# A change to a kernel

A Trainium2 kernel in raw Bass. Each change is traced through the code before it is run; then its result is given, and at the end why.

## The inputs

From the reference program:

~~~python
D_MODEL = 1024
BATCH = 1
SEQ = 512
DEPTH = 1
DEC_BATCH = 8
DEC_SEQ = 1
PAST_LEN = 2048
PAGE_SIZE = 128
HEAD_DIM = 64
GDN_HEADS = 8
FOX_HEADS = 8
GDN_WIDTH = GDN_HEADS * HEAD_DIM
FOX_WIDTH = FOX_HEADS * HEAD_DIM
MIX_WIDTH = GDN_WIDTH + FOX_WIDTH
CONV_WIDTH = 4
GDN_CHUNK = 64
FOX_BLOCK = 128
PROJ_SPLITS = (GDN_WIDTH, GDN_WIDTH, GDN_WIDTH, GDN_WIDTH, GDN_HEADS, GDN_HEADS, FOX_WIDTH, FOX_WIDTH, FOX_WIDTH, FOX_HEADS)
PROJ_WIDTH = 4 * GDN_WIDTH + 2 * GDN_HEADS + 3 * FOX_WIDTH + FOX_HEADS
PEER_HEADS = 8
N_KEYS = 128
N_EXPERTS = N_KEYS * N_KEYS
PEER_TOPK = 16
PEER_DK_HALF = 128
PEER_BLOCK = 256
N_MOD = 6
EPS = 1e-6
kernel_name = 'hymba_gdn_fox_peer_adaln_step'
~~~

The reference program's inputs, by name, type and shape:

~~~text
x_prompt: float32 [1, 512, 1024]
x_sample: float32 [8, 1, 1024]
cache_k: float32 [1, 160, 128, 8, 64]
cache_v: float32 [1, 160, 128, 8, 64]
cache_logf: float32 [1, 160, 128, 8]
state_conv: float32 [1, 8, 3, 1536]
state_delta: float32 [1, 8, 8, 64, 64]
page_table: int32 [8, 16]
c_prompt: float32 [1, 1024]
c_sample: float32 [8, 1024]
w_mod: float32 [1, 1024, 6144]
b_mod: float32 [1, 6144]
w_in: float32 [1, 1024, 3608]
conv_w: float32 [1, 4, 1536]
a_log: float32 [1, 8]
dt_bias: float32 [1, 8]
gdn_norm_w: float32 [1, 64]
fox_fb: float32 [1, 8]
w_out: float32 [1, 1024, 1024]
peer_wq: float32 [1, 1024, 2048]
peer_subkeys: float32 [1, 8, 2, 128, 128]
peer_u: float32 [1, 16384, 1024]
peer_v: float32 [1, 16384, 1024]
final_norm_w: float32 [1024]
~~~

## The kernel

This version passes the check below. Parts that the changes do not touch are left out, as marked.

~~~python
from contextlib import ExitStack
from dataclasses import dataclass
import concourse.bass as bass
from concourse import mybir
F32 = mybir.dt.float32
U32 = mybir.dt.uint32
I32 = mybir.dt.int32
ALU = mybir.AluOpType
ACT = mybir.ActivationFunctionType
AXX = mybir.AxisListType.X
P = 128
D_MODEL, SEQ, NB = 1024, 512, 8
# ... lines 13 to 15 left out
KT = D_MODEL // P
TILES = SEQ // P
# ... lines 18 to 20 left out
NEXP, NKEY, TOPK, PH = 16384, 128, 16, 8
# ... lines 22 to 27 left out
LATE = 1
# ... lines 29 to 44 left out
def hybrid_decoder_step(nc, a, o):
    ctx = ExitStack()
    with ctx:
        sems = {}
        def S(name):
            if name not in sems:
                sems[name] = ctx.enter_context(nc.semaphore(name))
            return sems[name]
        def sb(name, shape, dt=F32):
            return ctx.enter_context(nc.sbuf_tensor(name, shape, dt))
        def dram(name, shape):
            return nc.dram_tensor(name, shape, F32, kind="Internal").ap()
        ident = sb("ident", [P, P])
# ... lines 58 to 69 left out
        R2 = sb("R2", [P, 14700])
        banks = [ctx.enter_context(nc.psum_tensor(f"bank{i}", [P, 512], F32)) for i in range(8)]
        def part(_t, _at, _n, /, **dims):
            v = _t[:, _at:_at + _n]
            if not dims:
                return v
            names = list(dims)
            return v.rearrange(f"row ({' '.join(names)}) -> row {' '.join(names)}", **{k: dims[k] for k in names[1:]})
# ... lines 78 to 80 left out
        FQ = part(R1, 10240, 2048, j=4, t=SEQ)
        FK = part(R1, 12288, 2048, j=4, t=SEQ)
# ... lines 83 to 92 left out
        SST = part(R2, 10760, 1536, n=3, c=512)
        PSC = R2[:, 9224:9224 + CONV]
# ... lines 95 to 104 stand in the diff
        SQ_FIRST = R2[:, 11264:12288]
        TQ, TK, TKB, TQG = (part(R2, 2048 + i * 512, 512, j=4, c=P) for i in range(4))
# ... lines 107 to 139 left out
        SCS = part(R1, 4224, 2048)
# ... lines 141 to 145 left out
        late = Delta("D", R2[:, 3072:3584], R2[:, 2560:3072], G1S[:, 0:512], G1S[:, 512:1024],
# ... lines 147 to 156 left out
        HS2 = part(R2, 12652, 1024)
# ... lines 158 to 177 left out
        FV64, EI64, GT64 = R1[:, 6528:6544], R1[:, 6544:6560], R1[:, 6560:6576]
# ... lines 179 to 181 left out
        DOTS = R1[:, 11888:11896]
# ... lines 183 to 188 left out
        SUMG = R2[:, 11584:11588]
        NMX = R2[:, 11588:11592]
# ... lines 191 to 197 stand in the diff
            return X1[:, t % 2, :] if t < TILES else XS1[0:NB, :]
        IOTA16 = small[:, 847:863]
# ... lines 200 to 242 left out
        def wide(v, n):
            return v.rearrange("p (m o) -> p m o", o=1).to_broadcast([v.shape[0], v.shape[1], n])
        def FOUR(m):
            return m[:, :].rearrange("p (o c) -> p o c", o=1).to_broadcast([P, 4, P])
        def fox_out(j):
# ... lines 248 to 254 stand in the diff
        gt_d = dram("gt_d", [TILES, P, CONV])
        gz_d = dram("gz_d", [TILES, P, WID])
# ... lines 257 to 261 left out
        def take_bank(job, pool):
            n = taken[pool]
            taken[pool] += 1
            size = len(pools[pool])
            b = pools[pool][n % size]
            if n >= size:
                nc.tensor.wait_ge(S(f"bank{b}_free"), n // size)
            job_of[job] = (b, n // size + 1)
            newest[0] = job
            return banks[b]
        def full_bank(eng, job):
            b, use = job_of[job]
            eng.wait_ge(S(f"bank{b}_full"), use)
            return banks[b]
        def job_done(eng, job):
            b, use = job_of[job]
            eng.wait_ge(S(f"bank{b}_full"), use)
        def job_read(eng, job):
            b, use = job_of[job]
            eng.wait_ge(S(f"bank{b}_free"), use)
        def full(job):
            return S(f"bank{job_of[job][0]}_full")
        def free(job):
            return S(f"bank{job_of[job][0]}_free")
# ... lines 286 to 296 left out
        before = [next((m for m in range(n - 1, -1, -1) if slot_of[m] == slot_of[n]), None) for n in range(len(chunks))]
# ... lines 298 to 302 left out
        def ring_ready(eng, name):
            n = chunk_at[name]
            eng.wait_ge(S(f"ring{slot_of[n]}_loaded"), 16 * (slot_of[:n].count(slot_of[n]) + 1))
# ... lines 306 to 312 stand in the diff
        def value_turn(n):
            return 18 + n if n < 16 else FOX_STEPS + (max(0, (n - 16) // 2 - 1) if LATE == 1 else (n - 16) * 7 * LATE // 16)
# ... lines 315 to 319 left out
        for tile in range(1, TILES):
# ... lines 321 to 335 left out
        STEPS = 16
        UNITS = TILES * PH
# ... lines 338 to 365 left out
        SAMPLES = UNITS
        units = list(range(28)) + [SAMPLES] + list(range(28, UNITS))
        steps_ = [(n, s_) for n in units for s_ in range(NB if n == SAMPLES else STEPS)]
        at_step = {step_: g for g, step_ in enumerate(steps_)}
        AHEAD, BEHIND = 3, 2
        events = range(len(steps_) + BEHIND)
        def step_at(e):
            return steps_[e] if 0 <= e < len(steps_) else (None, None)
# ... lines 374 to 379 stand in the diff
            def mm(out, lhsT, rhs, start=True, stop=True, sem=None, **k):
                i = nc.tensor.matmul(out, lhsT, rhs, start=start, stop=stop, **k)
                if sem is not None:
                    i.then_inc(sem, 1)
                return i
            def tr(out, in_, sem=None):
                n = in_.shape[0]
                i = nc.tensor.transpose(out, in_, ident[0:n, 0:n])
                if sem is not None:
                    i.then_inc(sem, 1)
# ... lines 390 to 412 left out
            def mod_spread(j):
                pe.wait_ge(S("mod_row"), 4 * j + 4)
                b = take_bank(("mp", j), "A")
                for g in range(4):
                    mm(b[:, g * P:(g + 1) * P], ident[:, 32 * g:32 * g + 1].to_broadcast([P, P]), MR(j), sem=full(("mp", j)) if g == 3 else None)
                b = take_bank(("ms", j), "A")
                for g in range(4):
                    mm(b[0:NB, g * P:(g + 1) * P], ident[:, 32 * g + 1:32 * g + 9], MR(j), sem=full(("ms", j)) if g == 3 else None)
# ... lines 421 to 443 left out
            def narrow_out(name, w, cols, n_cols):
                b = take_bank(name, "D")
                for t in range(5):
                    n = P if t < 4 else NB
                    for k in range(KT):
                        last = t == 4 and k == KT - 1
# ... lines 450 to 479 left out
            def decay_sums():
# ... lines 481 to 484 left out
                mm(b[:, 32:64], ones[:, :], g32, sem=full("gsum"))
            def forget_rows(i):
                b = take_bank(("frow", i), "D")
                for t in range(i + 1):
                    at = b[0:8, t * P:(t + 1) * P]
                    mm(at, LOGF[:, t, :], upper[:, :] if t == i else lower[:, :], True, t >= i - 1, full(("frow", i)) if t == i else None)
                    for x in range(t + 1, i):
                        mm(at, LOGF[:, x, :], ones[:, :], False, x == i - 1)
# ... lines 493 to 497 left out
            for g, name in enumerate(("gq", "gk", "gv")):
                w = ring_ready(pe, name)
                for j in range(4):
                    cb = g * 4 + j
                    project(("cv", cb), "A", lambda k: w[:, k, j * P:(j + 1) * P], lambda k: HT[:, k, 0:SEQ])
                    if cb >= 2:
                        conv_back(cb - 2)
                samples_out(name, w)
# ... lines 506 to 515 stand in the diff
                    b = take_bank(("tail", q), "D")
                    for j in range(4):
# ... lines 518 to 525 left out
            def head_of(h):
                return slice((h % 2) * HD, (h % 2) * HD + HD), h // 2
            def fox_scores(u):
# ... lines 529 to 539 stand in the diff
                job_read(pe, ("sc", u))
                b = take_bank(("pT", u), "D")
                for k in range(i + 1):
                    tr(b[:, k * P:(k + 1) * P], PR[:, u % 2, k * P:(k + 1) * P], full(("pT", u)) if k == i else None)
            def fox_values(u):
                h, i = divmod(u, 4)
# ... lines 546 to 550 left out
            def forget_sums():
                job_read(pe, ("lp", 0))
                job_read(pe, ("lp", 1))
                for half in range(2):
                    rhs = SLOT2[:, 2112 + half * 512:2112 + half * 512 + 512]
                    b = take_bank(("lsum", half), "D")
                    mm(b[:, :], lower[:, :], rhs, sem=full(("lsum", half)))
                    b = take_bank(("ltot", half), "D")
                    mm(b[:, :], ones[:, :], rhs, sem=full(("ltot", half)))
# ... lines 560 to 563 left out
            def sample_max_spread():
                pe.wait_ge(S("sample_softmax"), 2)
                b = take_bank("smB", "D")
                mm(b[:, 0:64], ones[0:64, :], TDG[0:64, :], sem=full("smB"))
            def sample_sums():
                pe.wait_ge(S("sample_softmax"), 4)
                b = take_bank("ssum", "D")
                mm(b[:, 0:64], ones[:, :], M64, sem=full("ssum"))
# ... lines 572 to 586 left out
            def sample_turn(bb):
                job_read(pe, ("pv", bb))
                b = take_bank(("pt", bb), "D")
                for j in range(4):
                    mm(b[:, j:j + 1], VHEAD[:, bb % 2, j * P:(j + 1) * P], ones[:, 0:1], sem=full(("pt", bb)) if j == 3 else None)
# ... lines 592 to 622 left out
            def decay(i, hb):
                b = take_bank(("dec", i, hb), "D")
                for m, h in enumerate(range(hb, HEADS, 2)):
                    mm(b[:, m * P:(m + 1) * P], G[:, i, h:h + 1].to_broadcast([P, P]), upper[:, :],
                       sem=full(("dec", i, hb)) if m == 3 else None)
# ... lines 628 to 685 left out
            def state_step(i):
                b = take_bank(("dS", i), "D")
                for j in range(4):
                    mm(b[:, j * P:(j + 1) * P], delta(i).kG[:, j * P:(j + 1) * P], delta(i).VN[:, 2 * j:2 * j + 2, :].rearrange("p h d -> p (h d)"),
                       sem=full(("dS", i)) if j == 3 else None)
# ... lines 691 to 701 left out
            def mix_part(t, c, w, ks, last=None):
                n = P if t < 4 else NB
                job = ("wo", c, t)
                if job not in job_of:
                    take_bank(job, "D")
                    first = ks[0]
                else:
                    first = None
                last = last or (last is None and t > 0 and ks[-1] == KT - 1)
# ... lines 711 to 751 left out
            def scores(i, c):
# ... lines 753 to 755 left out
                for j in range(4):
                    mm(b[:, j * P:(j + 1) * P], QT[:, c * 4 + j, 0:P], KEYT[:, c * 4 + j, :], sem=full(("score", i, c)) if j == 3 else None)
                if i == TILES - 1:
                    b = take_bank(("score", 4, c), "D")
                    for j in range(4):
                        mm(b[0:NB, j * P:(j + 1) * P], QT[:, c * 4 + j, P:P + NB], KEYT[:, c * 4 + j, :], sem=full(("score", 4, c)) if j == 3 else None)
# ... lines 762 to 787 left out
            def post_slot(i, kind, c=0, j=0, q=0):
# ... lines 789 to 823 left out
                elif kind == "dS":
# ... lines 825 to 830 stand in the diff
            def value_step(g, n, s_):
                t, h = divmod(n, PH)
                k = n * STEPS + s_
                lo, hi = banks[(t % 2) * 2], banks[(t % 2) * 2 + 1]
                first, last = h == 0 and s_ == 0, h == PH - 1 and s_ == STEPS - 1
                if first and t >= 2:
# ... lines 837 to 841 left out
            def value_pair(g, n, s_):
# ... lines 843 to 845 left out
                first, last = h == 0 and s_ == 0, h == PH - 1 and s_ == STEPS - 2
# ... lines 847 to 864 left out
            for e in events:
                g = e - BEHIND
                n, s_ = step_at(g)
                if n == SAMPLES:
                    sample_step(g, s_)
                elif n is not None and n >= PAIRED * PH:
                    value_step(g, n, s_)
                elif n is not None and g % 2 == 0:
# ... lines 873 to 878 stand in the diff
                    tr(b[:, 0:8], EISF[0:NB, :])
                    tr(b[:, 8:16], GTS[0:NB, :], full("ixT"))
        @block.scalar
        def _(act):
# ... lines 883 to 886 left out
            A(small[:, 0:72], b[:, 0:72], ACT.Copy).then_inc(S("cT_ready"), 1)
# ... lines 888 to 890 left out
            A(small[:, 72:120], b[:, 0:48], ACT.Copy).then_inc(free("cwT"), 1)
            def first_root(t):
                n = P if t < 4 else NB
                act.wait_ge(S("sumsq"), t + 1)
                A(SS[0:n, 5 + t:6 + t], SS[0:n, t:t + 1], ACT.Sqrt, scale=1.0 / D_MODEL, bias=EPSB[0:n, :]).then_inc(S("root"), 1)
            def first_turned(t):
                n = P if t < 4 else NB
                for half in range(2):
                    b = full_bank(act, ("hT", t, half))
                    A(HT[:, half * 4:half * 4 + 4, t * P:t * P + n], b[:, 0:4 * n].rearrange("p (k n) -> p k n", k=4),
                      ACT.Copy).then_inc(S("hT_ready"), 1)
# ... lines 902 to 904 left out
            for j in range(4):
                b = full_bank(act, ("mp", j))
                A(MV[:, j // 2, j % 2 * 512:j % 2 * 512 + 512], b[:, :], ACT.Copy).then_inc(S("mv_in"), 1)
# ... lines 908 to 910 left out
                A(MV[0:NB, 2 + j // 2, j % 2 * 512:j % 2 * 512 + 512], b[0:NB, :], ACT.Copy).then_inc(S("mv_in"), 1)
                act.wait_ge(S("mv_in"), 2 * j + 2)
                act.sem_inc(free(("ms", j)), 1)
            def sample_rows(job, col, func, scale=1.0):
                b = full_bank(act, job)
                for g in range(4):
                    A(PS[0:NB, col + g * P:col + (g + 1) * P], b[32 * g:32 * g + NB, 0:P], func, scale=scale).then_inc(S("sample_cols"), 1)
# ... lines 918 to 921 left out
            for t in range(5):
                first_turned(t)
                if t < 4:
                    first_root(t + 1)
                    b = full_bank(act, ("fv", t))
                    A(VT[:, t, :], b[:, :], ACT.Copy).then_inc(free(("fv", t)), 1)
            sample_rows(("fq", 4), COL_FQ, ACT.Copy, HD ** -0.5)
            sample_rows(("fv", 4), COL_FV, ACT.Copy)
            for name, dst, scale, col in (("fq", FQ, HD ** -0.5, COL_FQ), ("fk", FK, 1.0, COL_FK)):
                if name == "fk":
                    sample_rows((name, 4), col, ACT.Copy, scale)
                for j in range(4):
                    b = full_bank(act, (name, j))
                    A(dst[:, j, :], b[:, :], ACT.Copy, scale=scale).then_inc(S(name + "_ready"), 1)
# ... lines 936 to 942 left out
            for t0, n, tt in ((0, P, 4), (4, NB, 1)):
                v = GW[0:n, t0:t0 + tt, :]
                A(v, v, ACT.Exp, scale=-1.0).then_inc(S("gate_exp"), 1)
# ... lines 946 to 955 left out
            for g, name in enumerate(("gq", "gk", "gv")):
                for j in range(4):
# ... lines 958 to 961 left out
                    A(CACC[:, cb % 2, :], b[:, :], ACT.Copy, scale=CW[:, 3, cb:cb + 1]).then_inc(S("conv_last_tap"), 1)
                    A(TAILI[:, cb, :], b[:, 509:512], ACT.Copy).then_inc(S("tails"), 1)
                    if cb >= 1:
                        conv_silu(cb - 1)
                sample_rows((name, 4), g * 512, ACT.Copy)
                act.sem_inc(S("sample_raw"), 1)
                if g == 1:
                    act.wait_ge(S("gsums"), 1)
# ... lines 970 to 983 stand in the diff
                A(SQ if i else SQ_FIRST, GT[:, i, 0:1024], ACT.Square).then_inc(S("gdn_sq"), 1)
# ... lines 985 to 987 left out
            for u in range(32):
# ... lines 989 to 993 left out
                A(PR[:, u % 2, 0:w], b[:, 0:w], ACT.Exp, bias=NM[:, u:u + 1], accum_out=RS[:, u:u + 1]).then_inc(free(("sc", u)), 1)
# ... lines 995 to 1009 left out
            A(SSM[0:64, 4:5], SSM[0:64, 2:3], ACT.Sqrt, scale=1.0 / HD, bias=EPSB[0:64, :]).then_inc(S("srule_act"), 1)
            def out_turned(i, half):
                n = P if i < 4 else NB
                b = full_bank(act, ("oT", i, half))
                A(HT[:, half * 4:half * 4 + 4, i * P:i * P + n], b[:, 0:4 * n].rearrange("p (k n) -> p k n", k=4),
                  ACT.Copy).then_inc(free(("oT", i, half)), 1)
            def out_roots(i):
                act.wait_ge(S("o_ss"), i + 1)
                A(RQO, RQO, ACT.Sqrt, scale=1.0 / HD, bias=EPSB).then_inc(S("o_root"), 1)
            def pair_turned(i, half):
                d = delta(i)
                for name, dst in ((("kb", d.TKB), ("qG", d.TQG)) if half else (("q", d.TQ), ("k", d.TK))):
                    b = full_bank(act, ("t" + name, i))
                    A(dst, b[:, :].rearrange("p (j c) -> p j c", j=4), ACT.Copy).then_inc(free(("t" + name, i)), 1)
            def decay_exp(i, hb):
                D = delta(i).BATCH[hb][0]
                act.wait_ge(S("exponents"), 2 * i + hb + 1)
                A(D, D, ACT.Exp).then_inc(S("decay_matrix"), 1)
            def solve_out(i, hb, lv):
# ... lines 1029 to 1031 left out
                A(delta(i).BATCH[hb][0], b[:, :].rearrange("p (m c) -> p m c", m=4), ACT.Copy,
                  scale=1.0 if i < LATE else -1.0).then_inc(free(("T", i, hb, lv)), 1)
            def corrected(i, hb, lv, name):
                b = full_bank(act, (name, i, hb, lv))
                A(delta(i).BATCH[hb][3 if name == "X" else 4], b[:, :].rearrange("p (m c) -> p m c", m=4),
                  ACT.Copy).then_inc(free((name, i, hb, lv)), 1)
            def keys_out(i):
                b = full_bank(act, ("wt", i))
                A(delta(i).WT, b[:, :].rearrange("p (j c) -> p j c", j=4), ACT.Copy).then_inc(free(("wt", i)), 1)
            def values_out(i):
                b = full_bank(act, ("vn", i))
                A(delta(i).VN, b[:, :].rearrange("p (h d) -> p h d", h=8), ACT.Copy).then_inc(free(("vn", i)), 1)
# ... lines 1044 to 1062 left out
            def root(name, t):
                n = P if t < 4 else NB
                act.wait_ge(S("sumsq"), nth_norm(name) + 1)
                A(SS[0:n, 5 + t:6 + t], SS[0:n, t:t + 1], ACT.Sqrt, scale=1.0 / D_MODEL, bias=EPSB[0:n, :]).then_inc(S("root"), 1)
            def second_turned(t, half):
# ... lines 1068 to 1070 left out
                A(HT[:, half * 4:half * 4 + 4, t * P:t * P + n], b[:, 0:4 * n].rearrange("p (k n) -> p k n", k=4),
                  ACT.Copy).then_inc(free(("h2T", t, half)), 1)
            def halves(t):
# ... lines 1074 to 1078 left out
                A(H2HIGH[64:P], high, ACT.Copy).then_inc(S("half_rows"), 1)
                A(H2HIGH[0:64], high, ACT.Copy).then_inc(S("half_rows"), 1)
                act.wait_ge(S("half_rows"), 3 * t + 2)
                A(high, low, ACT.Copy).then_inc(S("half_rows"), 1)
            def query_out(i, c, j):
# ... lines 1084 to 1087 left out
                A(QT[:, c * 4 + j, 0:n], b[:, 0:n], ACT.Copy).then_inc(free(("qT", i, c, j)), 1)
            def scores_out(i, c):
                b = full_bank(act, ("score", i, c))
                A(QT[:, c * 4:c * 4 + 4, 0:P], b[:, :].rearrange("p (b n) -> p b n", b=4), ACT.Copy).then_inc(free(("score", i, c)), 1)
                if i == TILES - 1:
                    b = full_bank(act, ("score", 4, c))
                    A(SCS[0:NB, c * 512:(c + 1) * 512], b[0:NB, :], ACT.Copy).then_inc(free(("score", 4, c)), 1)
            out_turned(0, 0)
            out_turned(4, 0)
            act.wait_ge(S("spilled"), 16 * (TILES - LATE))
            root("p0", 0)
            for q in range(4):
                b = full_bank(act, ("key", q))
                A(KEYT[:, q * 4:q * 4 + 4, :], b[:, :].rearrange("p (b n) -> p b n", b=4), ACT.Copy).then_inc(free(("key", q)), 1)
            second_turned(0, 0)
            second_turned(0, 1)
            def gates(n):
                act.wait_ge(S("picked"), n + 1)
                A(GAT[:, n % 4, :], FVS[:, n % 4, :], ACT.Exp, bias=NMX[:, n % 4:n % 4 + 1], accum_out=SUMG[:, n % 4:n % 4 + 1]).then_inc(S("gate_raw"), 1)
            def diagonal(g):
# ... lines 1108 to 1112 left out
                if k >= 4:
                    act.wait_ge(S("v_used"), at_step[divmod(k - 4, STEPS)] + 1)
                dst, ones_ = (DGH, FOLD) if n < PAIRED * PH else (DG, ident[:, :])
                A(dst[:, k % 4, :], ones_, ACT.Copy, scale=AG[:, n % 4, s_:s_ + 1]).then_inc(S("diagonal"), 1)
            def gelu(q):
                n, s_ = steps_[2 * q]
                act.wait_ge(S("dots"), 2 * q + 2)
                if n == SAMPLES:
                    act.wait_ge(S("sample_gates"), 1)
                    A(DOTS[:, s_:s_ + 2], DOTS[:, s_:s_ + 2], ACT.Gelu).then_inc(S("gelu"), 1)
# ... lines 1123 to 1126 left out
                for x in range(s_, s_ + 2):
                    if n == SAMPLES:
                        A(AM[:, 9 * x:9 * x + 1], DOTS[:, x:x + 1], ACT.Copy, scale=GTT[:, x:x + 1]).then_inc(S("weights"), 1)
                    else:
                        gate = (GATS if n < PAIRED * PH else GAT)[:, n % 4, x:x + 1]
                        A(AG[:, n % 4, x:x + 1], AG[:, n % 4, x:x + 1], ACT.Copy, scale=gate).then_inc(S("weights"), 1)
# ... lines 1133 to 1141 left out
            def post_slot(i, kind, c=0, j=0, q=0):
# ... lines 1143 to 1164 left out
                    values_out(i)
                elif kind == "out" and c == 2:
# ... lines 1167 to 1172 stand in the diff
                    halves(n // PH)
                if e % 2 and n is not None:
                    gelu(e // 2)
                if n is not None and n + 1 < UNITS and s_ == 6:
                    gates(n + 1)
                if n is not None and n % PH == 2 and PH < n < SAMPLES and s_ == 9:
# ... lines 1179 to 1181 left out
                if (n, s_) == (25, 6):
                    act.wait_ge(S("sample_picks"), 1)
# ... lines 1184 to 1189 stand in the diff
            V = nc.vector
            count = [0]
# ... lines 1192 to 1200 left out
            V.tensor_tensor(ident[:, :], E, C, ALU.is_equal).then_inc(S("ident_ready"), 1)
# ... lines 1202 to 1218 left out
            def mod_row(j, nth):
# ... lines 1220 to 1222 left out
                else:
                    dve.wait_ge(S(f"bmod{nth % 2}"), 64 * (nth // 2 - 1))
# ... lines 1225 to 1233 left out
            def norm_sum(x, out, ss):
                V.scalar_tensor_tensor(out, x, 1.0, x, ALU.mult, ALU.mult, accum_out=ss[0]).then_inc(S("sumsq"), 1)
# ... lines 1236 to 1270 left out
            def key_group(n):
                dve.wait_ge(S("kprod"), n + 1)
# ... lines 1273 to 1437 left out
            def forget_after():
                for half in range(2):
                    b = full_bank(dve, ("lsum", half))
                    at = slice(2112 + half * 512, 2624 + half * 512)
                    job_done(dve, ("ltot", half))
                    V.tensor_copy(SLOT2[:, at], b[:, :]).then_inc(free(("lsum", half)), 1)
                    b = full_bank(dve, ("ltot", half))
                    V.tensor_copy(LG[:, half * 512:(half + 1) * 512], b[:, :]).then_inc(free(("ltot", half)), 1)
# ... lines 1446 to 1453 stand in the diff
                settle()
# ... lines 1455 to 1465 left out
            def sample_max():
# ... lines 1467 to 1469 left out
                V.tensor_scalar(TDG[0:64, :], ident[0:64, 0:64], SMX[0:64, :], None, ALU.mult).then_inc(S("sample_softmax"), 1)
# ... lines 1471 to 1572 left out
            def exponents(i, hb):
                D = delta(i).BATCH[hb][0]
# ... lines 1575 to 1579 left out
            def decayed(i, hb):
                D, AT, AQ = delta(i).BATCH[hb][0:3]
# ... lines 1582 to 1698 left out
            def picks(n, src, fv, eix, paired=False):
                rows = slice(0, n)
# ... lines 1701 to 1774 left out
            def dot(g):
# ... lines 1776 to 1779 left out
                    else:
                        dve.wait_ge(S("h_ready"), nth_h2(n // PH) + 1)
# ... lines 1782 to 1789 stand in the diff
                x = n % 4
                dve.wait_ge(S("gate_raw"), n + 1)
# ... lines 1792 to 1795 left out
                else:
                    for a_, b in blocks:
                        dst, src_ = slice(64 * a_, 64 * a_ + 64), slice(64 * b, 64 * b + 64)
# ... lines 1799 to 1801 left out
            def sums_out(t):
                dve.wait_ge(S("g2_in"), 32)
                dve.wait_ge(S("v_used"), at_step[(t + 1) * PH - 1, STEPS - 1] + 1)
# ... lines 1805 to 1808 left out
            def residual(t):
# ... lines 1810 to 1813 left out
                V.scalar_tensor_tensor(x1_rows(t), y, 1.0, y, ALU.mult, ALU.mult, accum_out=SS[0:n, t:t + 1]).then_inc(S("sumsq"), 1)
# ... lines 1815 to 1822 left out
            def sample_gates():
# ... lines 1824 to 1826 left out
                V.tensor_scalar(GT64[0:64], GT64[0:64], SUM64[0:64], None, ALU.mult).then_inc(S("sample_picks"), 1)
# ... lines 1828 to 1835 left out
            def sample_sums():
                dve.wait_ge(S("g2_in"), 48)
                dve.wait_ge(S("v_used"), at_step[SAMPLES, NB - 1] + 1)
# ... lines 1839 to 1911 left out
        def _(pool):
# ... lines 1913 to 1918 stand in the diff
                n[0] += 1
# ... lines 1920 to 1922 left out
            job_done(pool, last_job[2])
            nc.gpsimd.indirect_dma_start(LG, None, a["cache_logf"][0].rearrange("n p h -> n (p h)"),
                                         bass.IndirectOffsetOnAxis(ap=PTI, axis=0)).then_inc(S("logf_pages"), 16)
            def key_product(n):
# ... lines 1927 to 1929 left out
                T(k, k, QB[:, n // 4 % 2:n // 4 % 2 + 1, :].to_broadcast([P, 4, 512]), ALU.mult).then_inc(S("kprod"), 1)
            def sample_conv(g):
# ... lines 1932 to 1936 left out
                    step(T(SCONV(g), SCONV(g), SST[0:NB, j, :], ALU.add))
# ... lines 1938 to 1943 stand in the diff
            SR = slice(0, 64)
            over_v = lambda v: wide(v, HD)
            over_k = lambda v: v.rearrange("p (o d) -> p o d", o=1).to_broadcast([64, HD, HD])
# ... lines 1947 to 1956 left out
            def mask(i, hb, lv):
# ... lines 1958 to 1964 left out
                T(M, AT, level[:, lv:lv + 1, :].to_broadcast([P, 4, P]), ALU.mult).then_inc(S(f"level{hb}"), 1)
# ... lines 1966 to 1989 left out
        def _(sp):
            def load(dst, src, sem, **k):
                sp.dma_start(dst, src, **k).then_inc(S(sem), 16)
            stored = {}
            def store(dst, src, sem):
                sp.dma_start(dst, src, allow_slow_non_contiguous=src.shape[-1] == 1).then_inc(S(sem), 16)
                stored[sem] = stored.get(sem, 0) + 16
# ... lines 1997 to 1999 left out
            def chunk(n):
                name, src = chunks[n]
                if before[n] is not None:
                    job_done(sp, last_job[before[n]])
                load(slot(name), src, f"ring{slot_of[n]}_loaded")
            def bmod(j):
                if j >= 6:
                    sp.wait_ge(S("mod_row"), 4 * (j - 1))
                for g in range(4):
                    at = j * 512 + g * P
                    load(BMR(j)[32 * g:32 * g + 9], a["b_mod"][:, at:at + P].to_broadcast([9, P]), f"bmod{j % 2}" if j >= 4 else f"bias{j}")
            def mod_store(j):
                sp.wait_ge(S("mod_row"), 4 * (j + 1))
                for g in range(4):
                    at = j * 512 + g * P
                    store(mod_d[:, at:at + P], MR(j)[32 * g:32 * g + 9], f"mod_out{j % 2}")
# ... lines 2016 to 2039 left out
            def page_numbers(n):
                return [sp.value_load(PTB[0:1, 4 * n + g:4 * n + g + 1], min_val=0, max_val=a["cache_k"].shape[1] - 1) for g in range(4)]
            def cache_group(cache, m, numbers):
                for g in range(4):
                    load(pages(m)[:, g, :], a[cache][0, bass.ds(numbers[g], 1)].rearrange("o p h d -> p (o h d)"), f"kv_in{buffer_of(m)}")
            def key_pages(n):
                numbers = page_numbers(n)
                b, q = divmod(n, 4)
                if q == 0:
                    if b >= 2:
                        sp.wait_ge(S("kprod"), 4 * (b - 1))
# ... lines 2051 to 2054 left out
            def sconv_load(g):
                if g:
                    sp.wait_ge(S("sconv_done"), g)
                load(SST[0:NB, :, :], a["state_conv"][0, :, :, g * 512:(g + 1) * 512], "sconv_in")
                load(SCW[0:NB, :, :], a["conv_w"][:, :, g * 512:(g + 1) * 512].to_broadcast([NB, 4, 512]), "sconv_in")
# ... lines 2060 to 2089 left out
            store(o["logf_prompt"][0, 0].rearrange("(t p) h -> p t h", p=P), LOGF[:, 0:4, :], "results_out")
            store(o["logf_sample"][0, :, 0], LOGF[0:NB, 4, :], "samples_out")
            for n in range(KEYS_BEFORE + 2, 25):
                key_pages(n)
            chunk(10)
            for n in range(25, 32):
                key_pages(n)
            sp.wait_ge(S("k_out"), 64)
# ... lines 2098 to 2125 stand in the diff
                store(samp_d[:, n, :], PSC[0:NB, n * 512:(n + 1) * 512], "samp_out")
            store(samp_d[:, 3, :], PS[0:NB, COL_Z:COL_Z + 512], "samp_out")
            store(sgate_d[0], BETA[0:NB, 4, :], "samp_out")
            store(sgate_d[1], G[0:NB, 4, :], "samp_out")
            for sem in ("samp_out", "samples_out"):
                sp.wait_ge(S(sem), stored[sem])
# ... lines 2132 to 2136 left out
            load(SSM[0:64, 0:1], sgate_d[0].rearrange("b (h o) -> b h o", o=1), "srule_in", allow_slow_non_contiguous=True)
            load(SSM[0:64, 1:2], sgate_d[1].rearrange("b (h o) -> b h o", o=1), "srule_in", allow_slow_non_contiguous=True)
# ... lines 2139 to 2151 stand in the diff
                    load(VNEW[:, (b % 2) * 512:(b % 2) * 512 + 512], o["v_sample"][0, b:b + 1, 0].rearrange("b h d -> b (h d)"), f"vnew_in{b % 2}")
            for t in range(LATE, TILES):
                store(gz_d[t], GZ[t], "gates_out")
            def tokens_out(t):
# ... lines 2156 to 2162 stand in the diff
                    store(o["delta_sample"][0].rearrange("b h k v -> (b h) (k v)"), SS0[0:64].rearrange("p k v -> p (k v)"), "srule_stored")
                if z == 32:
                    sp.wait_ge(S("srule"), 6)
                    store(samp_d[:, 5, :].rearrange(by_head, h=8), SV[0:64, 4, :], "srule_stored")
# ... lines 2167 to 2171 left out
                if z == FOX_STEPS:
                    for sem in ("mod_out0", "mod_out1"):
                        sp.wait_ge(S(sem), 256)
                    sp.wait_ge(S("gates_out"), 16 * (TILES - LATE))
# ... lines 2176 to 2193 left out
            sp.wait_ge(S("spilled"), 16 * (TILES - LATE))
# ... lines 2195 to 2209 left out
            def post_slot(i, kind, c=0, j=0, q=0):
# ... lines 2211 to 2220 left out
                elif kind == "oT":
# ... lines 2222 to 2224 left out
                    else:
                        load(G1S[0:NB], mod_d[1:9, 2 * D_MODEL:3 * D_MODEL], "g1_in")
                        tile_in(4)
                        sp.wait_ge(S("state"), 9)
                        for r_ in range(2):
                            store(o["delta_prompt"][0, 0].rearrange("(j a) d e -> a d j e", a=2)[r_], ST[r_ * HD:r_ * HD + HD, :, r_ * HD:r_ * HD + HD], "results_out")
                elif kind == "rest" and c == 2 and i == TILES - 1:
                    sp.wait_ge(S("h_ready"), nth_h2(3) + 1)
                    for x, dst in enumerate((SH2, SC2)):
# ... lines 2234 to 2248 stand in the diff
                        post_slot(*slot_)
                    if n > PH and n % PH == 2 and s_ == 12:
                        tile_out(n // PH - 1)
                        if n // PH + 1 < TILES:
# ... lines 2253 to 2270 stand in the diff
            sp.wait_ge(S("y_ready"), 5)
            store(o["y_prompt"][0, 3 * P:4 * P, :], H2[1], "y_out")
            for sem, n in stored.items():
                sp.wait_ge(S(sem), n)
_OUTS = [("y_prompt", (1, SEQ, D_MODEL)), ("y_sample", (NB, 1, D_MODEL)),
         ("k_prompt", (1, 1, SEQ, HEADS, HD)), ("v_prompt", (1, 1, SEQ, HEADS, HD)), ("logf_prompt", (1, 1, SEQ, HEADS)),
# ... lines 2277 to 2297 left out
~~~

## The check

Each version is built for the chip and then run in the instruction-level simulator with its race detector on. The run must end, and the outputs must be finite and agree with the reference within bounds. A version can fail by a data race, a semaphore race, a deadlock, NaN or inf, wrong values, a read of memory that it has not written, or a refusal by the build. The simulator fills memory that was never written with NaN and refuses most reads of bytes that still belong to an earlier tile. The race detector takes semaphore waits and drains, with what follows from them, as order. Queue order serves between TensorE's matmuls and transposes, except in the row-tile case below; on another engine it does not order a compute instruction's write after an earlier compute instruction's read, whatever the distance. It also counts as data races, when nothing orders them, two engines on one PSUM bank and 32-partition quadrant, reads included; two matmuls from different row tiles of one tiling mode into one bank and quadrant; and two Pool instructions in which different Q7 cores both read or both write the same 16 partitions, the cores being counted from each operand's start partition. A wait on an engine's compute instruction covers its earlier compute instructions. Most reads of SBUF or PSUM bytes last written under another tensor's name are refused, padding included.

## Change 1, to the kernel above

~~~diff
--- before.py
+++ after.py
@@ -95,10 +95,11 @@
         TAILO = R2[:, 6656:6656 + CONV]
         HFLAT = HT[:, :, :].rearrange("p k t -> p (k t)")
         PT = part(HFLAT, 1024, 1024, n=2, c=512)
-        FORGET = [HFLAT[0:8, 2048:2176], HFLAT[0:8, 256:512], HFLAT[0:8, 2176:2560], HFLAT[0:8, 512:1024]]
+        FQO = part(HFLAT, 2048, 2048, j=4, t=SEQ)
+        FORGET = R2[:, 8192:8704]
         SS0 = part(R2, 0, 4096, k=HD, v=HD)
         SSP = part(R2, 4096, 4096, k=HD, v=HD)
-        PR = part(R2, 8192, 1024, n=2, c=512)
+        PR = part(HFLAT, 0, 1024, n=2, c=512)
         SV = part(R2, 12288, 320, n=5, c=HD)
         QGT_, KB_, KBG_, KG_ = (R2[:, i * 512:(i + 1) * 512] for i in range(4))
         SQ = R1[:, 8704:9728]
@@ -191,7 +192,7 @@
         DG = part(R2, 11628, 512, n=4, c=P)
         DGH = part(R1, 11960, 256, n=4, c=64)
         GATS = part(R1, 12216, 64, t=4, n=16)
-        H2B = part(R2, 0, 2048, n=2, d=D_MODEL)
+        H2B = part(R2, 0, 8192, n=NB, d=D_MODEL)
         def h2_rows(t):
             return H2[t % 2] if t < TILES else HS2[0:NB, :]
         def x1_rows(t):
@@ -248,7 +249,6 @@
             return (EX if j == 0 else FQ[:, j - 1, :]).rearrange("p (t c) -> p t c", t=TILES)
         samp_d = dram("samp_d", [NB, 6, 512])
         sgate_d = dram("sgate_d", [3, NB, 8])
-        h2s_d = dram("h2s_d", [NB, D_MODEL])
         mod_d = dram("mod_d", [9, 6 * D_MODEL])
         scs_d = dram("scs_d", [NB, 2048])
         pick_d = dram("pick_d", [2, NB * PH, TOPK])
@@ -306,7 +306,7 @@
             return slot(name)
         FOX_STEPS = 34
         LEVELS_END = FOX_STEPS + 7 * LATE
-        MOD_AT = (2, 5, 8, 12, 15, 18, 21, 24)
+        MOD_AT = (1, 3, 5, 7, 9, 11, 13, 15)
         KEYS_BEFORE = 19
         def keys_at(cb):
             return range(KEYS_BEFORE + cb * (32 - KEYS_BEFORE) // 12, KEYS_BEFORE + (cb + 1) * (32 - KEYS_BEFORE) // 12)
@@ -374,6 +374,10 @@
         def slots_of(e):
             n, s_ = step_at(e)
             return slots_at.get(n * STEPS + s_, ()) if n is not None and n < SAMPLES else ()
+        def rows_at(e):
+            n, s_ = step_at(e)
+            x = (n - 24) * 8 + s_ // 2 if n in (24, 25) and s_ % 2 == 0 else None
+            return [divmod(x, 2)] if x is not None else []
         block = ctx.enter_context(nc.Block())
         @block.tensor
         def _(pe):
@@ -506,10 +510,11 @@
                 last_job.append(newest[0])
                 if g == 0:
                     decay_sums()
+                if g == 1:
+                    for i in range(TILES):
+                        forget_rows(i)
             conv_back(10)
             conv_back(11)
-            for i in range(TILES):
-                forget_rows(i)
             def tail_turns():
                 pe.wait_ge(S("tails"), 12)
                 for q in range(3):
@@ -529,11 +534,12 @@
                 h, i = divmod(u, 4)
                 if h == 0:
                     job_read(pe, ("frow", i))
+                if u == 0:
+                    pe.wait_ge(S("fox_zero"), 2)
                 b = take_bank(("sc", u), "A")
                 w = P * (i + 1)
-                r, j = head_of(h)
-                mm(b[:, 0:w], FQ[r, j, i * P:(i + 1) * P], FK[r, j, 0:w], True, False)
-                mm(b[:, 0:w], ident[0:8, h:h + 1].to_broadcast([8, P]), FORGET[i][:, 0:w], False, False)
+                mm(b[:, 0:w], (FQO if h % 2 else FQ)[:, h // 2, i * P:(i + 1) * P], FK[:, h // 2, 0:w], True, False)
+                mm(b[:, 0:w], ident[:, 32 * i + h:32 * i + h + 1].to_broadcast([P, P]), FORGET[:, 0:w], False, False)
                 mm(b[:, i * P:w], ident[:, :], hide_q[:, :], False, True, full(("sc", u)))
             def fox_turn(u):
                 i = u % 4
@@ -825,6 +831,9 @@
                     state_step(i)
                 elif kind == "oT":
                     out_turn(i, 0)
+            def sample_row(t, half):
+                b = take_bank(("row", t, half), "D")
+                mm(b[:, :], ident[0:NB, t:t + 1].to_broadcast([NB, P]), HS2[0:NB, half * 512:half * 512 + 512], sem=full(("row", t, half)))
             for q in range(4):
                 job_read(pe, ("key", q))
             job_read(pe, ("pv", 7))
@@ -873,6 +882,8 @@
                     value_pair(g, n, s_)
                 for slot_ in slots_of(e):
                     post_slot(*slot_)
+                for t, half in rows_at(e):
+                    sample_row(t, half)
                 if step_at(e) == (26, 2):
                     pe.wait_ge(S("picks_in"), 32)
                     b = take_bank("ixT", "D")
@@ -970,14 +981,17 @@
                     A(small[:, 690:722], small[:, 658:690], ACT.Exp).then_inc(S("decays"), 1)
                     A(small[:, 754:786], small[:, 754:786], ACT.Exp).then_inc(S("decays"), 1)
                     A(small[:, 722:754], small[:, 722:754], ACT.Exp).then_inc(S("decays"), 1)
+                    act.wait_ge(S("forget_cleared"), 1)
+                    for i in range(TILES):
+                        b = full_bank(act, ("frow", i))
+                        rows = slice(32 * i, 32 * i + 8)
+                        if i:
+                            A(FORGET[rows, 0:i * P], b[0:8, 0:i * P], ACT.Copy).then_inc(S("forget_cols"), 1)
+                            act.wait_ge(S("forget_cols"), i)
+                        A(FORGET[rows, i * P:(i + 1) * P], b[0:8, i * P:(i + 1) * P], ACT.Copy, scale=-1.0).then_inc(free(("frow", i)), 1)
+            A(FQO[64:P, :, :], FQ[64:P, :, :], ACT.Copy).then_inc(S("odd_queries"), 1)
             conv_silu(11)
             act.sem_inc(S("sample_ready"), 1)
-            for i in range(TILES):
-                b = full_bank(act, ("frow", i))
-                if i:
-                    A(FORGET[i][:, 0:i * P], b[0:8, 0:i * P], ACT.Copy).then_inc(S("forget_cols"), 1)
-                    act.wait_ge(S("forget_cols"), i)
-                A(FORGET[i][:, i * P:(i + 1) * P], b[0:8, i * P:(i + 1) * P], ACT.Copy, scale=-1.0).then_inc(free(("frow", i)), 1)
             job_done(act, ("cvT", 11))
             def squares(i):
                 act.wait_ge(S("sq_free"), i + 1)
@@ -1167,6 +1181,9 @@
                     out_roots(i)
                 elif kind == "oT":
                     out_turned(i, 0)
+            def sample_row(t, half):
+                b = full_bank(act, ("row", t, half))
+                A(H2B[:, t, half * 512:half * 512 + 512], b[:, :], ACT.Copy).then_inc(free(("row", t, half)), 1)
             for e in events:
                 n, s_ = step_at(e)
                 if n is not None and n % PH == s_ == 0 and 0 < n < PAIRED * PH:
@@ -1184,6 +1201,8 @@
                     A(GT64[0:64], FV64[0:64], ACT.Exp, bias=MX64[0:64], accum_out=SUM64[0:64]).then_inc(S("sample_exp"), 1)
                 for slot_ in slots_of(e - 1):
                     post_slot(*slot_)
+                for t, half in rows_at(e):
+                    sample_row(t, half)
             root("f3", 3)
         @block.vector
         def _(dve):
@@ -1446,8 +1465,8 @@
                 for half in range(2):
                     job_read(dve, ("lsum", half))
                     job_read(dve, ("ltot", half))
-            def forget_pages(late, early_):
-                for g in range(late, early_ - 1, -1):
+            def forget_pages(last, first):
+                for g in range(last, first - 1, -1):
                     settle()
                     step(V.tensor_tensor(TP[:, :, :, g], TP[:, :, :, g], TP[:, :, :, g + 1], ALU.add))
             def forget_total():
@@ -1782,8 +1801,9 @@
                 dve.wait_ge(S(f"uv_in{g % UN}"), 16 * (g // UN + 1))
                 u = UV[g % UN][:, 0:1024]
                 if n == SAMPLES:
-                    dve.wait_ge(S(f"h2b_in{s_ % 2}"), 16 * (s_ // 2 + 1))
-                    V.scalar_tensor_tensor(u, u, 1.0, H2B[:, s_ % 2, :], ALU.mult, ALU.mult, accum_out=DOTS[:, s_:s_ + 1]).then_inc(S("dots"), 1)
+                    for half in range(2):
+                        job_read(dve, ("row", s_, half))
+                    V.scalar_tensor_tensor(u, u, 1.0, H2B[:, s_, :], ALU.mult, ALU.mult, accum_out=DOTS[:, s_:s_ + 1]).then_inc(S("dots"), 1)
                 else:
                     V.scalar_tensor_tensor(u, u, 1.0, H2HIGH if s_ % 2 and n < PAIRED * PH else H2[n // PH % 2], ALU.mult, ALU.mult, accum_out=DOT[:, n % 4, s_:s_ + 1]).then_inc(S("dots"), 1)
             def gate_scale(n):
@@ -1913,6 +1933,7 @@
             nc.gpsimd.iota(ints[:, 0, :], [[0, P]], base=0, channel_multiplier=1).then_inc(S("iota"), 1)
             nc.gpsimd.iota(ints[:, 1, :], [[1, P]], base=0, channel_multiplier=0).then_inc(S("iota"), 1)
             nc.gpsimd.memset(FIRST_ROWS[:, :, :], 0.0).then_inc(S("rows_cleared"), 1)
+            nc.gpsimd.memset(FORGET, 0.0).then_inc(S("forget_cleared"), 1)
             T = nc.gpsimd.tensor_tensor
             n = [0]
             def step(ins):
@@ -1938,6 +1959,10 @@
                 pool.sem_inc(S("sconv_done"), 1)
             for n_ in range(32):
                 key_product(n_)
+            job_done(pool, ("gv", 4))
+            nc.gpsimd.memset(FQO[0:64, :, :], 0.0).then_inc(S("fox_zero"), 1)
+            pool.wait_ge(S("odd_queries"), 1)
+            nc.gpsimd.memset(FQ[64:P, :, :], 0.0).then_inc(S("fox_zero"), 1)
             sample_conv(0)
             sample_conv(1)
             sample_conv(2)
@@ -2098,28 +2123,32 @@
             sconv_load(0)
             chunk(11)
             chunk(12)
-            sconv_load(1)
-            sconv_load(2)
             sp.wait_ge(S("kred"), 32)
             bmod(4)
             bmod(5)
+            sconv_load(1)
             sp.wait_ge(S("sample_raw"), 3)
             store(o["conv_sample"][0, :, 0:2], a["state_conv"][0, :, 1:3], "samples_out")
             store(o["conv_sample"][0, :, 2], PS[0:NB, 0:CONV], "samples_out")
             sp.wait_ge(S("tail_out"), 3)
             store(o["conv_prompt"][0, 0], TAILO[0:3, :], "samples_out")
+            def next_mod(m):
+                mod_store(m)
+                if m + 2 < 12:
+                    bmod(m + 2)
+                chunk(m + 9)
+            next_mod(4)
             sp.wait_ge(S("new_score"), 1)
             store(sgate_d[2], SN[0:NB, :], "samp_out")
             for sem in ("samp_out", "samples_out"):
                 sp.wait_ge(S(sem), stored[sem])
             load(LNB, o["logf_sample"][0, :, 0].rearrange("(o b) h -> o (b h)", o=1).to_broadcast([P, 64]), "new_in")
             load(SC[0:1, :, :, 16], sgate_d[2:3].rearrange("o b h -> o h b"), "new_in", allow_slow_non_contiguous=True)
-            def next_mod(m):
-                mod_store(m)
-                if m + 2 < 12:
-                    bmod(m + 2)
-                chunk(m + 9)
-            for m in range(4, 7):
+            next_mod(5)
+            sconv_load(2)
+            for n in range(2):
+                cache_group("cache_v", 32 + n, page_numbers(n))
+            for m in range(6, 9):
                 next_mod(m)
             sp.wait_ge(S("sconv_silu"), 1)
             for n in range(3):
@@ -2139,13 +2168,15 @@
             load(NW, a["gdn_norm_w"].to_broadcast([P, HD]), "srule_in")
             def value_pages(n):
                 b, q = divmod(n, 4)
-                numbers = page_numbers(n)
+                if n >= 2:
+                    numbers = page_numbers(n)
                 if buffer_of(32 + n) == 3 and group_before(32 + n) is None:
                     job_done(sp, ("sc", 31))
                 before_ = group_before(32 + n)
                 if before_ is not None and before_ >= 32:
                     sp.wait_ge(S("values_read"), before_ - 32 + 1)
-                cache_group("cache_v", 32 + n, numbers)
+                if n >= 2:
+                    cache_group("cache_v", 32 + n, numbers)
                 if q == 0:
                     if b >= 2:
                         job_done(sp, ("pv", b - 2))
@@ -2156,7 +2187,7 @@
                 sp.wait_ge(S("normed"), t + 1)
                 store(gt_d[t], GT[:, t, :], "spilled")
             for z in range(LEVELS_END):
-                if z - 2 in MOD_AT[3:]:
+                if z - 2 in MOD_AT[5:]:
                     next_mod(4 + MOD_AT.index(z - 2))
                 if z == 30:
                     sp.wait_ge(S("srule"), 4)
@@ -2234,15 +2265,10 @@
                         load(dst[0:NB], mod_d[1:9, (3 + x) * D_MODEL:(4 + x) * D_MODEL], "mv2_in")
                 elif kind == "turn" and c == 4 and j == 0:
                     sp.wait_ge(S("h_ready"), nth_h2(4) + 1)
-                    store(h2s_d, HS2[0:NB, :], "h2s_out")
                     load(G2S[0:NB], mod_d[1:9, 5 * D_MODEL:6 * D_MODEL], "g2_in")
             def tile_out(t):
                 sp.wait_ge(S("y_ready"), t + 1)
                 store(o["y_prompt"][0, t * P:(t + 1) * P, :], H2[t % 2], "y_out")
-            def sample_row(t):
-                if t >= 2:
-                    sp.wait_ge(S("dots"), at_step[SAMPLES, t - 2] + 1)
-                load(H2B[:, t % 2, :], h2s_d[t:t + 1, :].to_broadcast([P, D_MODEL]), f"h2b_in{t % 2}")
             for n in range(UNITS):
                 for s_ in range(STEPS):
                     for slot_ in slots_at.get(n * STEPS + s_, ()):
@@ -2253,18 +2279,16 @@
                             tile_in(n // PH + 1)
                     if n == 22 and s_ == 8:
                         job_read(sp, ("score", 4, 3))
-                        store(scs_d, SCS[0:NB, :], "h2s_out")
-                        sp.wait_ge(S("h2s_out"), 32)
+                        store(scs_d, SCS[0:NB, :], "picks_out")
+                        sp.wait_ge(S("picks_out"), 16)
                         load(P64[0:64].rearrange("p a n -> p (a n)"), scs_d.rearrange("b (h x) -> (b h) x", h=PH), "scores_in")
                     if n == 25 and s_ == 10:
                         sp.wait_ge(S("sample_picks"), 2)
-                        store(pick_d[0], EI64[0:64], "h2s_out")
-                        store(pick_d[1], GT64[0:64], "h2s_out")
-                        sp.wait_ge(S("h2s_out"), 64)
+                        store(pick_d[0], EI64[0:64], "picks_out")
+                        store(pick_d[1], GT64[0:64], "picks_out")
+                        sp.wait_ge(S("picks_out"), 48)
                         load(EISF[0:NB], pick_d[0].rearrange("(b h) k -> b (h k)", h=PH), "picks_in")
                         load(GTS[0:NB], pick_d[1].rearrange("(b h) k -> b (h k)", h=PH), "picks_in")
-                        for t in range(NB):
-                            sample_row(t)
                     if n == 29 and s_ == 12:
                         sp.wait_ge(S("y_ready"), 4)
                         store(o["y_sample"][:, 0, :], HS2[0:NB, :], "results_out")
~~~

### Trace

1. Hunks in order.
- Layout: new `FQO` = HFLAT 2048:4096; `FORGET` becomes R2 8192:8704 on 128 partitions; `PR` moves from R2 8192 to HFLAT 0:1024.
- `H2B` grows from R2 0:2048 to R2 0:8192; `h2s_d` is dropped.
- `MOD_AT` becomes 1, 3, ..., 15.
- `rows_at(e)`: 16 (t, half) jobs at units 24 and 25.
- PE: `forget_rows` moves to g == 1; `fox_scores` waits on `fox_zero` 2 and uses 128-row operands; `sample_row` matmuls into pool "D".
- ACT: the `FORGET` copies move to g == 1 behind `forget_cleared`; a copy FQ[64:] to FQO[64:] raises `odd_queries`; `sample_row` copies the bank into `H2B`.
- DVE: parameter rename; `dot` waits with `job_read(("row", s_, half))`.
- Pool: memset of `FORGET`; memsets of FQO[0:64] and FQ[64:].
- SP: `sconv_load`, `next_mod` and two value-page loads reordered; `h2s_out` becomes `picks_out`; the `sample_row` loads and the `h2s_d` store are removed.

2. `FQO` aliases HT. With KT = 8 and `HT[:, k, t * P:t * P + n]` for t = 4, n = 8, a k row holds at least 520 columns, so HFLAT 2048:4096 lies in k = 3 to 7, which the projections read as `HT[:, k, 0:SEQ]`. Is the Pool memset behind the last PE read? `job_done(pool, ("gv", 4))` precedes it. PE issues `samples_out("gv", w)` after ("cv", 11), and a wait on one instruction covers the engine's earlier ones. ACT's `A(FQO[64:P], FQ[64:P])` stands after the loop, so after `sample_rows(("gv", 4), ...)`, whose first line is `full_bank(act, job)`. Both writers are ordered behind those reads. Whether a later PE job still reads HT is in lines left out.

3. FQ[64:] zeroing. ACT reads FQ[64:] and raises `odd_queries`; Pool runs `pool.wait_ge(S("odd_queries"), 1)` and then the memset. ACT wrote FQ itself, with `fq_ready` increments. Does a wait order that write before the new copy? ACT has waited on ("cv", cb) and ("gv", 4) banks from pools whose reuse waits on `bank_free`. Distance down the queue does not order this read after a write; whether ACT waits on `fq_ready` after its own copies is in lines left out. SP's or DVE's other reads of FQ before the memset are not printed. The two Pool memsets cover partitions 0:64 and 64:128. Counted from each start partition, each uses cores 0 to 3 on disjoint partitions, so no 16-partition group is written by two cores.

4. `fox_zero`: two increments from Pool, one wait for 2 at u == 0, met only by both. The second increment follows `odd_queries`, so the wait also covers ACT's FQO write. Values: for h = 0, lhsT = FQ[:, 0, ...] has rows 64: zero, so only rows 0:64 of FK contribute; for h = 1, FQO has rows 0:64 zero. That equals the old `head_of` slices. `fox_out(j)` writes FQ[:, j-1]: slot 0 is written with pair 1 (heads 2, 3), when heads 0 and 1 are done, as before. Odd heads now read FQO, which removes reads of FQ.

5. `FORGET` at R2 8192:8704. It ends below `PSC` (9224) and starts above `TAILO` (6656 + 1536 = 8192) and `SSP` (4096 + 4096 = 8192), both exactly adjacent. The Pool memset is at the kernel's start. Does another view occupy R2 8192:8704 between that memset and fox, for instance an early weight, MV or page buffer? The old tenant `PR` was first written only at fox time, so earlier use of those bytes was possible; lines 83 to 92 and 107 to 139 are left out. If something overwrote them with finite data, the selector column would multiply unselected rows by 0; ordering would be the issue, and it cannot be read here.

6. `FORGET` copies, i = 0..3: rows 0:8, 32:40, 64:72, 96:104, all quadrant starts, the input being b[0:8] in PSUM. i = 0 writes columns 0:128; i = 3 writes 0:384, waits `forget_cols` 3, then writes 384:512 and frees the bank. The score matmul for u = 7 (h = 1, i = 3) uses ident column 97 against FORGET[:, 0:512]; every byte was written by the memset, so no NaN meets a zero. At u = 7 the four `job_read(pe, ("frow", i))` waits made at h == 0 order the read. All three matmuls now have K = 128, one row tile.

7. Deadlock at g == 1? PE takes four "D" banks after `samples_out("gk")`. ACT handles ("gk", 4) in `sample_rows`, then waits `gsums` 1 (job "gsum", issued at g == 0), then frees frow 0..3 in PE's order. ACT's conv work for cb ≤ 7 needs only PE jobs issued earlier; `conv_silu(6)` precedes. The ("cvT", cb) readers could hold a "D" bank that frow needs, but `conv_back(5)` is the last one before, and its silu is already done. LOGF's readiness wait for `forget_rows` is not printed; `store(o["logf_prompt"]...)` shows it is produced early.

8. `PR` in HFLAT 0:1024: first written by ACT's Exp after ("sc", 0) is full, which follows all projections in PE order. The old FORGET pieces occupied 256:1024 the same way. PT 1024:2048 and FQO 2048:4096 are disjoint from it. Later `out_turned` writes HT after ("oT", ...) jobs, which follow the last score matmul on PE.

9. `rows_at`: n = 24, s_ = 0, 2, ..., 14 gives x = 0..7, (0,0) to (3,1); n = 25 gives x = 8..15, ending (7,1). All 16 jobs come before SAMPLES, which follows unit 27. PE and ACT visit them at the same e, but ACT runs `slots_of(e - 1)` where PE runs `slots_of(e)`. At e, PE takes banks for slots(e), then the row; ACT frees the row before slots(e). The row's bank waits only for a job a pool size back, so with two or more banks and few slots per event this resolves.

10. `sample_row` on PE reads `HS2[0:NB]` with no wait of its own. The removed store had `sp.wait_ge(S("h_ready"), nth_h2(4) + 1)`. Is PE behind that write? The "turn" slot with c == 4 transposes the sample h2 (("h2T", 4, half)) among PE's slots of tile 3, which end before unit 24, so PE consumed HS2 before unit 24. The later overwrite of HS2 with y follows `sample_sums`, behind `v_used` at (SAMPLES, 7), raised by later PE work. Operand: lhsT [8, 128] broadcast, rhs [8, 512], output one bank.

11. `H2B` now covers R2 2048:8192 as well, where `TQ..TQG` (2048:4096) and the first two fields of `late` (2560:3584) live. ACT writes t = 2 at (24, 8), t = 3 at (24, 12). Are the delta tiles finished? Tile 3's mixer must precede its h2 and scores, which the sample scores follow in `scores(TILES - 1, c)`. PE's row job is issued after those, so ACT's `full_bank` inherits the chain. Tenants of 4096:8192 in this phase are defined in lines left out.

12. DVE's `job_read(dve, ("row", s_, half))` waits for `bank_free` ≥ use, a count passed long before; the increments on that semaphore up to `use` are chained through PE's `take_bank`, so the value is unambiguous.

13. `picks_out`: one store gives 16, two more give 48; the waits match, and the last two stores are issued after the wait for 16.

14. SP order: `next_mod` runs m = 4, 5, 6..8, then MOD_AT[5:] gives index 5..7, m = 9..11: each once. `next_mod(4)` waits `mod_row` 20 before `new_in` loads; `next_mod(8)` waits 36 (fox step near 9) before the `srule_in` loads and the value pages from n = 2 on, first used after step 18. `sconv_load(2)` waits `sconv_done` 2, which Pool raises independently of fox. Whether the early `cache_group` loads lose the buffer-3 wait depends on `buffer_of`, which is not printed; `kred` 32 was awaited earlier.

15. No printed line shows a fault. The riskiest new access is PE's unwaited read of `HS2`, closed by PE's own turn of h2. Open risks are unseen R2 tenants and the tighter `MOD_AT` chain. The forecast is a pass, with moderate confidence.

Verdict before the run: it passes the check (chance of passing: 57 in 100).

### Result

The version failed with a data race.

~~~text
RaceCondition: Serialization hazard (Pool instruction with Q7 core 4 writing SBUF partitions 64-79 then Pool instruction with Q7 core 0 writing SBUF partitions 64-79): the earlier instruction is Pool instruction #42 and engine Pool is only synchronized with Pool instructions through #39 when the current instruction issues; two Q7 cores both reading, or both writing, the same 16 SBUF partitions at the same time can corrupt data and hang the Pool engine (seen on trn2 hardware). Make the Pool engine wait for the earlier instruction's completion before it issues the current one.
Earlier instruction:
I-15155 :  PL TensorTensor wait:S[qb_in1]>=64 out=[dt.float32@MV_set+2048:[[4096, 128], [1, 2048]]] in=[dt.float32@MV_set+2048:[[4096, 128], [1, 2048]], dt.float32@RING_set+12096:[[12672, 128], [0, 4], [1, 512]]] op=AluOpType.mult  update:S[kprod]++1
Current instruction:
I-15159 :  PL Memset wait:S[odd_queries]>=1 out=[dt.float32@R1_set+927744:[[14336, 64], [1, 2048]]] mode=Const constant=0  update:S[fox_zero]++1
~~~

## Trying a fix

The earlier instruction, Pool #42, is a `key_product` multiply over 128 partitions, likely the last (n = 31); its core 4 writes partitions 64-79. The current one is the change's `nc.gpsimd.memset(FQ[64:P, :, :], 0.0)`. Cores are counted from start partition 64, so core 0 writes 64-79. Its wait on `odd_queries` leaves Pool synchronized only through #39. Trace step 3 compared only the two new memsets, not this memset with 128-partition neighbours. Before it, Pool must see its own `kprod` reach 32, the count of the 32 products. The same slip exists on the far side: a later full-height write such as `mask` uses core 4 on partitions 64-79. The left-out body of `step` likely orders that, but a wait on `fox_zero` at the memset makes it certain.

~~~diff
--- before.py
+++ after.py
@@ -1963,5 +1963,7 @@
             nc.gpsimd.memset(FQO[0:64, :, :], 0.0).then_inc(S("fox_zero"), 1)
             pool.wait_ge(S("odd_queries"), 1)
+            pool.wait_ge(S("kprod"), 32)
             nc.gpsimd.memset(FQ[64:P, :, :], 0.0).then_inc(S("fox_zero"), 1)
+            pool.wait_ge(S("fox_zero"), 2)
             sample_conv(0)
             sample_conv(1)
~~~

`kprod` rises once per product, all 32 already issued, so the new wait ends and covers #42 and Pool's earlier compute instructions. `fox_zero` reaches 2 from the two memsets just issued, so the second wait ends too and shields later Pool writes. Neither wait adds an increment or uses space. The remaining risk is a second fault that the first hid: unseen tenants of R2 under the wider `H2B`, or the reordered loads. A pass is somewhat more likely than not. Chance of passing: 66 in 100.

The patched version passed the check.

The run confirms that completion waits on `kprod` and `fox_zero` clear the message, and that it hid no second fault that the check finds; the patched version was not run on a chip. The `kprod` wait cures the overlap. The `fox_zero` wait was not tested alone: its need rests on a guess at the left-out body of `step`. So the sentence "The same slip exists on the far side" says more than is shown: no message reports such a pair, and the lines that could order a later full-height write are left out. It gives up any overlap of the `FQ` memset with the start of `sample_conv(0)`.

## Why change 1 failed

The deciding rule comes from the check's description and the message: Pool cores are counted from the operand's start partition, so one 16-partition group can belong to two cores in neighbouring instructions, whatever tensors they name. The Trainium skill's "GPSIMD Engine Reference" agrees that consecutive Pool instructions are no barrier between cores. In the passing kernel `sample_conv(0)` followed `key_product`, and its printed operand `SST[0:NB, j, :]` starts at partition 0.

The trace in hindsight. Step 3 went wrong: "Counted from each start partition, each uses cores 0 to 3 on disjoint partitions, so no 16-partition group is written by two cores." It applied the right rule to one pair and left out other Pool instructions in flight.

The same hunk prints `for n_ in range(32): key_product(n_)` directly above, and `T(k, k, QB[...].to_broadcast([P, 4, 512]), ALU.mult)` shows 128 partitions, so cores 4 to 7 write 64:128. Between that loop and the memset of `FQ[64:P]` the waits printed are on a TensorE job and on `odd_queries`, with none on `kprod` or `fox_zero`.

Step 15's "No printed line shows a fault" is therefore false, and the riskiest new access was this memset, not the read of `HS2`. The open risks that it named, unseen R2 tenants and the `MOD_AT` chain, did not show as faults when the patched version ran.

To carry over. When a change adds or moves a Pool instruction, count its cores from each operand's start partition. Compare them with the Pool instructions that may still be in flight on either side of it, in any tensor. Where different cores both read, or both write, the same 16 partitions, the later instruction must be ordered after the earlier one's completion, by a wait on Pool's own completion semaphore, by a drain, or by a wait on another engine that already follows that completion.
